# A change to a kernel

A Trainium2 kernel in Tile. Each change is traced through the code before it is run; then its result is given, and at the end why.

## The inputs

From the reference program:

~~~python
D_MODEL = 1024
BATCH = 1
SEQ = 512
DEPTH = 2
GRID_W = 64
CTX_LEN = 256
N_MIXERS = 3
EPS = 1e-6
N_HEADS = 16
N_KV_HEADS = 4
HEAD_DIM = D_MODEL // N_HEADS
Q_PER_KV = N_HEADS // N_KV_HEADS
QKV_DIM = (N_HEADS + 2 * N_KV_HEADS) * HEAD_DIM
ROPE_THETA = 10000.0
Q_BLOCK = 128
POOL_WINDOWS = (2, 4, 8, 16)
POOL_GROUP = D_MODEL // len(POOL_WINDOWS)
SSM_D_INNER = 2 * D_MODEL
SSM_HEAD_DIM = 64
SSM_HEADS = SSM_D_INNER // SSM_HEAD_DIM
SSM_GROUPS = 4
SSM_HPG = SSM_HEADS // SSM_GROUPS
SSM_STATE = 128
SSM_CONV = 4
SSM_CHUNK = 128
SSM_GN = SSM_GROUPS * SSM_STATE
SSM_CONV_DIM = SSM_D_INNER + 2 * SSM_GN
SSM_IN_DIM = SSM_D_INNER + SSM_CONV_DIM + 2 * SSM_HEADS
DT_MIN = 0.001
DT_MAX = 0.1
MOE_GROUPS = 4
MOE_EXPERTS_PER_GROUP = 8
MOE_EXPERTS = MOE_GROUPS * MOE_EXPERTS_PER_GROUP
MOE_TOPK = 2
MOE_HIDDEN = 512
MOE_BLOCK = 256
N_ATTN_LAYERS = (DEPTH + 2) // N_MIXERS
N_POOL_LAYERS = (DEPTH + 1) // N_MIXERS
N_SSM_LAYERS = DEPTH // N_MIXERS
~~~

The reference program's inputs, by name, type and shape:

~~~text
x: float32 [1, 512, 1024]
c: float32 [1, 1024]
ctx: float32 [1, 256, 1024]
c_ctx: float32 [1024]
w_ada: float32 [2, 1024, 6144]
b_ada: float32 [2, 6144]
norm_mix_g: float32 [2, 1024]
norm_ffn_g: float32 [2, 1024]
final_norm_g: float32 [1024]
attn_w_qkv: float32 [1, 1024, 1536]
attn_w_o: float32 [1, 1024, 1024]
attn_q_norm_g: float32 [1, 64]
attn_k_norm_g: float32 [1, 64]
pool_w: float32 [1, 4, 256, 256]
pool_scale: float32 [1, 1024]
ssm_w_in: float32 [0, 1024, 5184]
ssm_conv_w: float32 [0, 4, 3072]
ssm_conv_b: float32 [0, 3072]
ssm_dt_bias: float32 [0, 2, 32]
ssm_a_log: float32 [0, 2, 32]
ssm_d: float32 [0, 2, 32]
ssm_norm_g: float32 [0, 2048]
ssm_w_out: float32 [0, 2048, 1024]
moe_w_router_group: float32 [2, 1024, 4]
moe_w_router_expert: float32 [2, 1024, 32]
moe_w_gate_up: float32 [2, 32, 1024, 1024]
moe_w_down: float32 [2, 32, 512, 1024]
~~~

## The kernel

This version passes the check below. Parts that the changes do not touch are left out, as marked.

~~~python
from collections import deque
from contextlib import ExitStack
import numpy as np
import concourse.bass as bass
import concourse.tile as tile
from concourse import bacc, mybir
from concourse.bass import ds
from concourse.bass_utils import run_bass_kernel_spmd
F32 = mybir.dt.float32
F32R = mybir.dt.float32r
BF16 = mybir.dt.bfloat16
I32 = mybir.dt.int32
# ... lines 13 to 16 left out
D = 1024
KD = D // 128
SEQ = 512
NT = SEQ // 128
# ... lines 21 to 23 left out
HD = 64
# ... lines 25 to 47 left out
_C = {}
_off = 0
for _n, _w in (("ident", 128), ("iota", SEQ), ("tcol", NT), ("w8", EPG), ("w4", NG),
               ("edge", 4 * 16), ("tri", 128), ("cos", NT * HD), ("sin", NT * HD)):
    _C[_n] = (_off, _off + _w)
    _off += _w
NCONST = _off
def make_consts():
    c = np.zeros((128, NCONST), np.float32)
    def put(n, v):
        a, b = _C[n]
        c[:, a:b] = v
    p = np.arange(128)
    put("ident", np.eye(128))
    put("tri", p[:, None] < p[None, :])
# ... lines 63 to 69 left out
    nf = HD // 4
# ... lines 71 to 74 left out
    cs = np.repeat(np.cos(ang), 2, axis=1).reshape(NT, 128, HD).transpose(1, 0, 2)
    sn = np.sin(ang)
    sn = np.stack([-sn, sn], axis=-1).reshape(NT, 128, HD).transpose(1, 0, 2)
    put("cos", cs.reshape(128, -1))
    put("sin", sn.reshape(128, -1))
    return c
class Stream:
# ... lines 82 to 86 left out
    def add(self, src, shape, key=None):
        self.todo.append((src, shape, key))
    def fill(self, limit=None):
        if limit is not None:
            self.limit = limit
        while self.todo and self.out < self.limit:
            src, shape, key = self.todo.popleft()
            t = self.pool.tile(shape, F32, tag="s8", name="wt")
            for z, part in enumerate(src if isinstance(src, list) else [src]):
                self.nc.sync.dma_start(t[:, z] if isinstance(src, list) else t, part)
            self.ready.append((key, t))
            self.out += 1
    def get(self, *key):
        while True:
            for n, (k, t) in enumerate(self.ready):
                if not key or k == key:
                    del self.ready[n]
                    return t
            self.fill(max(self.limit, self.out + 1))
    def done(self, n=1):
        self.out -= n
        self.fill()
def bcast_rows(ap, n):
    return bass.AP(tensor=ap.tensor, offset=ap.offset, ap=[[0, 128], [1, n]])
# ... lines 111 to 116 left out
class Banks:
    def __init__(self, pool, bufs, names=None):
        self.pool, self.bufs, self.names = pool, bufs, names or {}
    def tile(self, shape, dt, tag=None, name=None, bufs=None):
        tag = self.names.get(tag, tag)
        return self.pool.tile(shape, dt, tag=tag, name=name, bufs=self.bufs[tag])
class Fixed:
    def __init__(self, banks):
        self.tiles = {t: [banks.tile([128, 512], F32, tag=t, name="f" + t) for _ in range(n)] for t, n in banks.bufs.items()}
        self.n = dict.fromkeys(self.tiles, 0)
    def tile(self, shape, dt, tag=None, name=None, bufs=None):
        self.n[tag] += 1
        return self.tiles[tag][self.n[tag] % len(self.tiles[tag])]
class Kernel:
    def __init__(self, tc, a, out, stop=None):
        self.tc, self.nc, self.a, self.out, self.stop = tc, tc.nc, a, out, stop
    def build(self):
        tc, nc, a = self.tc, self.nc, self.a
        with ExitStack() as es:
            self.es = es
            pool = lambda s, name, bufs=1, **k: s.enter_context(tc.tile_pool(name=name, bufs=bufs, **k))
            self.pool = pool
            self.cp = pool(es, "const")
            self.dp = pool(es, "dram", space=bass.MemoryType.DRAM)
            self.sm = pool(es, "small", 2)
# ... lines 142 to 149 left out
            with ExitStack() as sm:
                self.mp = pool(sm, "moe", 1)
                self.pm = Banks(pool(sm, "psmoe", 1, space=PSUM),
                                {"g": 1, "u": 1, "t": 1, "y": 2, "ga": 1, "c": 2}, {"tr": "y", "lg": "ga"})
# ... lines 154 to 166 left out
    def load_x(self):
        self.xt = [self.big([128, 2, D], F32, "x") for _ in range(2)]
# ... lines 169 to 172 left out
    def load_consts(self):
        nc, a, cp = self.nc, self.a, self.cp
        ca = _C["edge"][1]
        self.cst = cp.tile([128, ca], F32, name="cst")
        rows = self.rowsA = cp.tile([96, 128], F32, name="rowsA")
        nc.sync.dma_start(self.cst[:, :128], a["consts"][:, :128])
        for i, n in enumerate(("c", "c_ctx")):
            nc.sync.dma_start(rows[8 * i:8 * i + 8], a[n].rearrange("(k p) -> k p", p=128))
        self.xc = self.big([128, NC_, D], F32, "xc")
# ... lines 182 to 184 left out
        nc.sync.dma_start(rows[48:96], a["b_ada"][0].rearrange("(k p) -> k p", p=128))
        g = lambda n: self.cst[:, _C[n][0]:_C[n][1]]
        self.ident, self.iota = g("ident"), g("iota")
        self.tcol, self.w8, self.w4, self.edge = g("tcol"), g("w8"), g("w4"), g("edge")
        self.tri_b = cp.tile([128, 128], BF16, name="tri_b")
        self.ones_b = cp.tile([128, 128], BF16, name="ones_b")
        nc.vector.memset(self.ones_b, 1.0)
        self.ones = cp.tile([128, 32], F32, name="ones")
        nc.vector.memset(self.ones, 1.0)
        self.cols = cp.tile([128, 144], F32, name="cols")
        self.AB = {}
        self.AB2 = {}
        self.gates = cp.tile([128, 512], F32, name="gates")
        nc.gpsimd.memset(self.gates, 0.0)
    def gate_biases(self, i, queue):
        for h, m in enumerate((2, 5)):
            queue.dma_start(self.gates[64 * h:64 * h + 64].rearrange("(j c) n -> j c n", c=32)[:, 0],
                              self.a["b_ada"][i, m * D:(m + 1) * D].rearrange("(j n) -> j n", j=2))
    def load_late_consts(self):
        n = self.cst.shape[1]
        self.nc.sync.dma_start(self.cst[:, 128:], self.a["consts"][:, 128:n])
    def plan_stream(self):
        a = self.a
        st = self.st = Stream(self.nc, self.s8)
        def ada(i, b, ks=range(KD)):
            for k in ks:
                st.add(a["w_ada"][i][k * 128:(k + 1) * 128, b * 2048:(b + 1) * 2048], [128, 2048], ("ada", i, b, k))
        def qkv(n):
            for h in range(2):
                st.add(a["attn_w_qkv"][h * 512:(h + 1) * 512, n * 512:(n + 1) * 512].rearrange("(k p) n -> p k n", p=128),
                       [128, 4, 512], ("qkv", n, h))
        def ada_half(z):
            for q in range(4):
                rows = a["w_ada"][0][q * 256:(q + 1) * 256, :2048].rearrange("(s p) (m h n) -> s p m h n", s=2, m=2, h=2)
                st.add([rows[s, :, :, z] for s in range(2)], [128, 2, 2, 512], ("ada0", z, q))
# ... lines 220 to 228 stand in the diff
        ada(0, 2)
        ada(1, 0)
        def out(n, h):
            st.add(a["attn_w_o"][:, 4 * h:4 * h + 4, n * 512:(n + 1) * 512], [128, 4, 512], ("out", n, h))
        ada(1, 1, [0])
        out(0, 0)
        ada(1, 1, [1])
        out(0, 1)
        ada(1, 1, [2])
        out(1, 0)
        out(1, 1)
        ada(1, 1, range(3, KD))
        def up(i, p):
            if p in ENDS:
                for k in range(KD):
                    st.add([rows2(a["moe_w_gate_up"][i, e], k // 2)[:, k % 2] for e in (2 * p, 2 * p + 1)], [128, 2, D])
                return
            for q in range(4):
                for e in (2 * p, 2 * p + 1):
                    st.add(rows2(a["moe_w_gate_up"][i, e], q), [128, 2, D])
        def down(i, p):
# ... lines 250 to 253 left out
                               [128, 2, 2, 512])
                return
            for q in range(2):
                for e in (2 * p, 2 * p + 1):
                    st.add(rows2(a["moe_w_down"][i, e], q), [128, 2, D])
        for i in range(2):
            for p in range(NPAIR):
                up(i, p)
                down(i, p)
            if i == 0:
                ada(1, 2)
    def cond_columns(self, ps):
        nc = self.nc
        nc.scalar.activation(self.rowsA[0:16], self.rowsA[0:16], AF.Silu)
        p = ps.tile([128, 512], F32, tag="tr", name="pc")
        nc.tensor.transpose(p[:, :96], self.rowsA, self.ident[:96, :96])
        nc.vector.tensor_copy(self.cols[:, :96], p[:, :96])
        self.cond = self.cp.tile([128, KD, 32], F32, name="cond")
# ... lines 272 to 307 stand in the diff
        self.ada_ib = i, b
        self.ada_ps = ps.tile([128, 512], F32, tag=tag, name="ada_ps")
        self.ada_k = 0
    def ada_part(self):
        nc = self.nc
        k, j = divmod(self.ada_k, 4)
        if j == 0:
            self.ada_w = self.st.get("ada", *self.ada_ib, k)
        nc.tensor.matmul(self.ada_ps[32 * j:32 * j + 32], self.cond[:, k], self.ada_w[:, j * 512:(j + 1) * 512],
                         start=(k == 0), stop=(k == KD - 1), tile_position=(0, 32 * j))
        if j == 3:
            self.st.done()
        self.ada_k += 1
        if self.ada_k == 4 * KD:
            self.ada_rows = self.sm.tile([128, 512], F32, name="ada_rows", bufs=1)
            nc.vector.tensor_copy(self.ada_rows, self.ada_ps)
    def ada_sums(self, i, b, other=()):
# ... lines 325 to 327 left out
        for k in range(KD):
            w = self.st.get("ada", i, b, k)
            for j in range(4):
                q = slice(j * 512, (j + 1) * 512)
                if k in other:
                    nc.scalar.activation(w[:, q] if k else acc[:, q], w[:, q], AF.Copy, scale=self.cond[:, k, 0:1])
                    if k:
                        nc.gpsimd.tensor_tensor(acc[:, q], acc[:, q], w[:, q], op=ALU.add)
                elif k == 0:
                    nc.vector.tensor_scalar(acc[:, q], w[:, q], self.cond[:, k, 0:1], None, op0=ALU.mult)
                else:
                    nc.vector.scalar_tensor_tensor(acc[:, q], w[:, q], self.cond[:, k, 0:1], acc[:, q], op0=ALU.mult, op1=ALU.add)
                if j == 3:
                    self.st.done()
                yield
    def ada_sums2(self, i, b):
# ... lines 344 to 346 left out
        for k in range(KD):
            w = self.st.get("ada", i, b, k)
            u, v = slice(0, ADA_CUT), slice(ADA_CUT, 2048)
            if k:
                nc.vector.scalar_tensor_tensor(acc[:, u], w[:, u], self.cond[:, k, 0:1], acc[:, u], op0=ALU.mult, op1=ALU.add)
                nc.scalar.activation(w[:, v], w[:, v], AF.Copy, scale=self.cond[:, k, 0:1])
                nc.gpsimd.tensor_tensor(acc[:, v], acc[:, v], w[:, v], op=ALU.add)
            else:
                nc.vector.tensor_scalar(acc[:, u], w[:, u], self.cond[:, k, 0:1], None, op0=ALU.mult)
                nc.scalar.activation(acc[:, v], w[:, v], AF.Copy, scale=self.cond[:, k, 0:1])
            self.st.done()
            yield
    def ada_total(self, i, b, no_dve=False):
        nc = self.nc
        p = self.bank("tr")
        acc = self.acc.popleft()
        for j in range(4):
            nc.tensor.matmul(p[32 * j:32 * j + 32], self.ones, acc[:, j * 512:(j + 1) * 512], start=True, stop=True,
                             tile_position=(0, 32 * j))
        rows = self.sm.tile([128, 512], F32, name="ada_rows", bufs=1)
        (nc.scalar.copy if no_dve else nc.vector.tensor_copy)(rows, p)
        return lambda: self.ada_place(i, b, rows, self.ps3, no_dve=no_dve)
    def ada_some(self, n):
        for _ in range(n):
            k = next(self.ada, None)
            if k is None:
                return
            if k == 0:
                self.ada_begin(self.ps, 0, 1)
# ... lines 376 to 379 left out
            if k == 4 * KD:
                self.ada_end(self.ps3)
    def ada_end(self, ps, tag="tr"):
        self.ada_place(*self.ada_ib, self.ada_rows, ps, tag)
    def ada_place(self, i, b, rows, ps, tag="tr", no_dve=False):
        nc = self.nc
        eng = nc.gpsimd if no_dve else nc.vector
        if b:
            q = slice(64 * (b - 1), 64 * b)
            eng.tensor_tensor(self.gates[q], self.gates[q], rows[q], op=ALU.add)
        p = ps.tile([128, 512], F32, tag=tag, name="pa")
        pv = p.rearrange("p (n j c) -> p n j c", n=4, c=32)
        for n in range(4):
            nc.tensor.transpose(p[:, n * 128:(n + 1) * 128], rows[:, n * 128:(n + 1) * 128], self.ident)
        gains = {1: self.cols[:, 16 + 8 * i:24 + 8 * i], 4: self.cols[:, 32 + 8 * i:40 + 8 * i]}
        tv = lambda z: z.rearrange("p (j n) -> p n j", j=2)
        for m in (2 * b, 2 * b + 1):
            if m in (2, 5):
                continue
            t = self.cp.tile([128, KD], F32, name=f"mod{i}{m}")
            j0 = 2 * (m % 2)
            bias = self.cols[:, 48 + 48 * i + 8 * m:56 + 48 * i + 8 * m]
            src = pv[:, :, j0:j0 + 2, 0]
            if no_dve:
                nc.scalar.copy(tv(t), src)
                src = tv(t)
            eng.tensor_tensor(tv(t), src, tv(bias), op=ALU.add)
# ... lines 407 to 409 left out
    def row_bcast(self, bank, m, g, eng=None):
        nc = self.nc
        for h in range(2):
            j = (0 if m == 2 else 2) + h
            p = bank("tr")
            nc.tensor.matmul(p, self.ident[:, 32 * j:32 * j + 1].to_broadcast([128, 128]), self.gates, start=True, stop=True)
            (nc.scalar.copy if eng is nc.scalar else nc.vector.tensor_copy)(g[:, h * 512:(h + 1) * 512], p)
    def rstd_steps(self, r, ss, first, name):
        nc, sm, n = self.nc, self.sm, r.shape[1]
        v, t = (sm.tile([128, n], F32, name=name + z) for z in "vt")
        nc.vector.scalar_tensor_tensor(v, ss, 1.0 / D, first, op0=ALU.mult, op1=ALU.add)
# ... lines 421 to 428 left out
    def rstd_of(self, ss, n, d, name, fill=None):
        nc, sm = self.nc, self.sm
        v = sm.tile([128, n], F32, name=name + "v")
        nc.vector.tensor_scalar(v, ss, 1.0 / d, EPS, op0=ALU.mult, op1=ALU.add)
        r = sm.tile([128, n], F32, name=name + "r")
        nc.scalar.activation(r, v, AF.Sqrt)
        if fill:
            fill()
        nc.vector.reciprocal(r, r)
        t = sm.tile([128, n], F32, name=name + "t")
        nc.vector.tensor_mul(t, r, r)
        nc.vector.tensor_mul(t, t, v)
        nc.vector.tensor_scalar(t, t, -0.5, 1.5, op0=ALU.mult, op1=ALU.add)
        nc.vector.tensor_mul(r, r, t)
        return r
    def sumsq(self, xs, outs):
        nc = self.nc
        ss = self.sm.tile([128, len(xs)], F32, name="ss")
        for j, x in enumerate(xs):
            junk = outs[j]
            if j % 2 == 0:
                nc.scalar.activation(junk, x, AF.Square, accum_out=ss[:, j:j + 1])
            else:
                nc.vector.scalar_tensor_tensor(junk, x, 1.0, x, op0=ALU.mult, op1=ALU.mult, accum_out=ss[:, j:j + 1])
        return ss
    def big(self, shape, dt, name):
        return self.s8.tile(shape, dt, tag="s8", name=name)
    def split(self, w, hi, lo, eng=None):
        self.nc.scalar.activation(hi, w, AF.Copy)
        (eng or self.nc.vector).tensor_tensor(lo, w, hi.bitcast(F32), op=ALU.subtract)
    def weight_parts(self, *key, engs=(None,)):
        whl, steps = {}, []
        def step(h, k):
            if k == 0:
                w = self.st.get(*key, h)
                for part in range(2):
                    whl[part, h] = self.big([128, 4, 512], F32R, "whl")
                whl[h] = w
            self.split(whl[h][:, k], whl[0, h][:, k], whl[1, h][:, k], engs[k % len(engs)])
            if k == 3:
                self.st.done()
        return whl, deque(lambda h=h, k=k: step(h, k) for h in range(2) for k in range(4))
    def matmul3(self, p, lhs, whl, ks=range(KD)):
        for k in ks:
            for n, (pa, pb) in enumerate(((0, 0), (0, 1), (1, 0))):
                self.nc.tensor.matmul(p, lhs(pa, k), whl[pb, k // 4][:, k % 4], start=(k + n == 0), stop=(k == KD - 1 and n == 2))
    def attention_layer(self, sa):
# ... lines 476 to 480 left out
        self.ps = Banks(pool(sa, "psA", 1, space=PSUM), {"o": 1, "ada": 1}, {"lg": "ada"})
        with ExitStack() as s1:
            self.ps3 = Banks(pool(s1, "psP", 1, space=PSUM), {"mm": 4, "tr": 2})
            self.project(s1)
        self.ps3 = Banks(pool(sa, "psS", 1, space=PSUM), {"S": 2, "PT": 2}, {"tr": "PT"})
        with ExitStack() as s2:
            self.pp = pool(s2, "P", 2)
            self.attend()
        self.yp = pool(sa, "y", 4)
        self.norm_attended()
    def project(self, s1):
        nc, a, st, pool, sm, ps, ps3 = self.nc, self.a, self.st, self.pool, self.sm, self.ps, self.ps3
        ap = self.ap
        tp = pool(s1, "tmpA", 1)
        rest = self.big([128, 6 * NT * HD + 256], F32, "rest")
        rope = rest[:, 128:128 + 2 * NT * HD].rearrange("p (a t d) -> p a t d", a=2, d=HD)
        rows1 = rest[:48, 128 + 2 * NT * HD:256 + 2 * NT * HD]
        tabs = {n: rest[:, 256 + z * NT * HD:256 + (z + 2) * NT * HD].rearrange("p (a t d) -> p a t d", a=2, d=HD)
                for z, n in ((2, "q"), (4, "k"))}
        gq = ap.tile([128, 2, HD], F32, name="gq")
        ident_r = ap.tile([128, 128], F32R, name="ident_r")
# ... lines 502 to 516 stand in the diff
        xnj = lambda j: xn[j // 2][:, j % 2]
        def square(js, n, eng, ss):
            x, o = self.xc[:, js[n] - NT] if js[n] >= NT else self.x(js[n]), xnj(js[n])
            if eng is nc.scalar:
                nc.scalar.activation(o, x, AF.Square, accum_out=ss[:, n:n + 1])
            else:
                nc.vector.scalar_tensor_tensor(o, x, 1.0, x, op0=ALU.mult, op1=ALU.mult, accum_out=ss[:, n:n + 1])
        def scale(js, n, eng, r):
            x, o = self.xc[:, js[n] - NT] if js[n] >= NT else self.x(js[n]), xnj(js[n])
            if eng is nc.scalar:
# ... lines 527 to 532 stand in the diff
        square(js, 1, nc.vector, ss)
        r = self.rstd_of(ss, 2, D, "n2")
        scale(js, 0, nc.vector, r)
        scale(js, 1, nc.scalar, r)
        hT, ph = {}, {}
        def h_turn(cond, k):
            j0, n = ((0, NT), (NT, NC_))[cond]
            if cond == 0:
                p = ps3.tile([128, 512], F32, tag="tr", name="ph")
            else:
                if k % 2 == 0:
                    ph["c"] = ps3.tile([128, 512], F32, tag="mm" if k < 4 else "tr", name="ph")
                p = ph["c"][:, (k % 2) * 256:(k % 2 + 1) * 256]
            for j in range(n):
                nc.tensor.transpose(p[:, j * 128:(j + 1) * 128], xnj(j0 + j)[:, k * 128:(k + 1) * 128], self.ident)
            ph[cond, k] = p
        def h_make(cond, k):
            tg = f"q{k % 3 + 1}"
            h32 = tp.tile([128, 512], F32, tag=tg, bufs=2, name="h32")
            if cond == 0:
                if k % 4 == 0:
                    for part in range(2):
                        hT[part, k // 4] = self.big([128, 4, SEQ], F32R, "hT")
                hi, lo = (hT[z, k // 4][:, k % 4] for z in range(2))
            else:
                hi, lo = (hT[z, 2][:, k:k + 2].rearrange("p k t -> p (k t)") for z in range(2))
            w = 512 // (1 + cond)
            for z in range(1 + cond):
# ... lines 561 to 587 stand in the diff
            if j < NT:
                self.matmul3(p, lambda z, k: hT[z, k // 4][:, k % 4, j * 128:(j + 1) * 128], whl, ks)
            else:
                self.matmul3(p, lambda z, k: hT[z, 2][:, k, (j - NT) * 128:(j - NT + 1) * 128], whl, ks)
            return p
        def turned(ch, j, p, meanwhile):
            nh, tab = (8, tabs["q"]) if ch < 2 else (NKV, tabs["k"])
            w = nh * HD
            sq = tp.tile([128, 512], F32, tag="q2", name="sq", bufs=2)
            nc.scalar.activation(sq[:, :w], p[:, :w], AF.Square)
            placed()
            if self.v is None:
                self.v = self.big([128, NT + NC_, NKV * HD], F32, "v")
            if ch == 2:
                nc.scalar.activation(self.v[:, j], p[:, 256:512], AF.Copy)
            ss = sm.tile([128, nh], F32, name=f"ssh{nh}")
            nc.vector.tensor_reduce(ss, heads(sq[:, :w]), axis=AX, op=ALU.add)
            r = self.rstd_of(ss, nh, HD, f"h{nh}", meanwhile)
            q1 = tp.tile([128, 8, HD], F32, name="q1", bufs=2)[:, :nh]
            nc.vector.tensor_tensor(q1, heads(p[:, :w]), r[:, :, None].to_broadcast([128, nh, HD]), op=ALU.mult)
            if j >= NT:
                nc.vector.tensor_tensor(q1, q1, gq[:, 1][:, None, :].to_broadcast([128, nh, HD]), op=ALU.mult)
                return ch, j, q1, None
            q2 = tp.tile([128, 8, HD], F32, name="q2", bufs=2)[:, :nh]
            for e in range(2):
                nc.gpsimd.tensor_tensor(q2[:, :, e::2], q1[:, :, 1 - e::2],
                                        tab[:, 1, j, e::2][:, None, :].to_broadcast([128, nh, HD // 2]), op=ALU.mult)
            q3 = tp.tile([128, 8, HD], F32, name="q3", bufs=2)[:, :nh]
            nc.vector.tensor_tensor(q3, q1, tab[:, 0, j][:, None, :].to_broadcast([128, nh, HD]), op=ALU.mult)
            return ch, j, q3, q2
        def parted(ch, j, q3, q2, eng=nc.vector):
            if q2 is not None:
                q = q3 if eng is nc.vector else rest[:, 128:128 + 8 * HD].rearrange("p (h d) -> p h d", d=HD)
                eng.tensor_tensor(q, q3, q2, op=ALU.add)
                q3 = q
            hl = ap.tile([128, 8, 2, HD], F32R, name="hl")
            if eng is nc.gpsimd:
                eng.tensor_copy(hl[:, :, 0], q3)
                eng.tensor_tensor(hl[:, :, 1], q3, hl[:, :, 0].bitcast(F32), op=ALU.subtract)
            elif ch < 2:
                self.split(q3, hl[:, :, 0], hl[:, :, 1])
            else:
                self.split(q3[:, :, None, :].to_broadcast([128, NKV, 2, HD]), hl[:, :NKV], hl[:, NKV:])
            return ch, j, hl
        def place(ch, j, hl):
            tok = slice(j * 128, (j + 1) * 128)
            if self.kT is None:
                self.kT = [self.big([128, 2, NKEY], F32R, "kT") for _ in range(4)]
            if ch < 2 and j == 0:
                self.qT[ch] = [self.big([128, 4, SEQ], F32R, "qT") for _ in range(2)]
            for h4 in range(2):
                pt = self.ps3.tile([128, 512], F32R, tag="tr", name="pqt")
                for h in range(4):
                    nc.tensor.transpose(pt[:, h * 128:(h + 1) * 128], hl[:, 4 * h4 + h].rearrange("p a d -> p (a d)"), ident_r)
                if ch < 2:
                    later.append((self.qT[ch][h4][:, :, tok], pt.rearrange("p (h t) -> p h t", h=4)))
                else:
                    for kp in range(2):
                        later.append((self.kT[2 * kp + h4][:, :, tok],
                                      pt[:, kp * 256:(kp + 1) * 256].rearrange("p (h t) -> p h t", h=2)))
        later = []
# ... lines 649 to 666 stand in the diff
            def meanwhile():
                if n - 2 in P2:
                    P3[n - 2] = parted(*P2.pop(n - 2))
                if work:
                    work.popleft()()
            if n - 1 in P1:
                P2[n - 1] = turned(*P1.pop(n - 1), meanwhile)
            else:
                meanwhile()
            if work:
                work.popleft()()
# ... lines 678 to 690 stand in the diff
            h_turn(1, k)
        half[4] = product(*seq[4], whl, ps.tile([128, 512], F32, tag="o", name="pmm"), range(4))
        work.popleft()()
        for k in (4, 6):
            h_make(1, k)
            work.popleft()()
        work.popleft()()
        nxt, work = self.weight_parts("qkv", 0)
        for n, (ch, j) in enumerate(seq):
            if n in (6, 10):
                while work:
                    work.popleft()()
                whl, (nxt, work) = nxt, self.weight_parts("qkv", 1) if n < 10 else (None, deque())
            P1[n] = ch, j, product(ch, j, whl, half[n], range(4, KD)) if n in half else product(ch, j, whl)
            if n < 2:
                for k in (4 + 2 * n, 5 + 2 * n):
# ... lines 707 to 714 stand in the diff
        N = len(seq)
        self.ada_some(16)
        others(N, None)
        placed()
        hl = parted(*P2.pop(N - 1), nc.gpsimd)
        self.last = lambda: (place(*hl), placed())
        nc.scalar.activation(sm.tile([128, 1], F32, name="warm", bufs=1), self.ones[:, 0:1], AF.Exp)
        self.ada_some(ADA_FIRST)
    def attend(self):
        nc, st, sm, ps, ps3 = self.nc, self.st, self.sm, self.ps, self.ps3
        NK = NT + NC_
        steps = [(kp, qt, gp, kvl) for kp in range(2) for qt in range(NT) for gp in range(2) for kvl in range(2)]
        P, pT, o, S, mx, total, R, over = {}, {}, {}, {}, {}, {}, {}, []
        def scores(n):
            kp, qt, gp, kvl = steps[n]
            P[n] = self.pp.tile([128, 2, NKEY], F32, name="P")
            for g in range(2):
                s = S[n, g] = ps3.tile([128, 1024], F32, tag="S", name="S")
# ... lines 733 to 736 left out
                m = mx[n, g] = sm.tile([128, 1], F32, name="mx", bufs=4)
                nc.vector.tensor_reduce(m, s[:, :NKEY], axis=AX, op=ALU.max, negate=True)
        def expo(n):
            _, _, gp, kvl = steps[n]
            if n % 4 == 0:
                total[n // 4] = sm.tile([128, 4, 2], F32, name="total")
# ... lines 743 to 745 left out
        def turn(n, c2):
            if c2 == 0:
                pT[n] = self.big([128, NK, 256], F32, "pT")
            pt = ps3.tile([128, 2, 256], F32, tag="PT", name="PT")
            for cc in range(2):
                for g in range(2):
                    c = 2 * c2 + cc
                    nc.tensor.transpose(pt[:, cc, g * 128:(g + 1) * 128], P[n][:, g, c * 128:(c + 1) * 128], self.ident)
            return pT[n][:, 2 * c2:2 * c2 + 2], pt
        def values(n, cs):
            kp, qt, gp, _ = steps[n]
            if gp == 0 and cs[0] == 0:
                o[n // 4] = ps.tile([128, 512], F32, tag=("o", "ada")[n // 4 % 2], name="o")
            for c in cs:
                for kvl in range(2):
                    nc.tensor.matmul(o[n // 4][64 * kvl:64 * kvl + 64, gp * 256:(gp + 1) * 256],
                                     self.v[:, c, (2 * kp + kvl) * HD:(2 * kp + kvl + 1) * HD], pT[n - 1 + kvl][:, c],
                                     start=(c == 0), stop=(c == NK - 1), tile_position=(0, 64 * kvl))
# ... lines 764 to 771 left out
        def inverse(q):
# ... lines 773 to 775 left out
            nc.gpsimd.tensor_copy(t[:, 0].rearrange("p (g e d) -> p g e d", g=4, e=2), s[:, :, :, None].to_broadcast([128, 4, 2, HD]))
            R[q] = t
        def turn_inverse(q):
            t = R[q]
            r = ps.tile([128, 512], F32, tag=("ada", "o")[q % 2], name="r")
            for g in range(4):
                nc.tensor.transpose(r[:, g * 128:(g + 1) * 128], t[:, 0, g * 128:(g + 1) * 128], self.ident)
            nc.scalar.copy(t[:, 1], r)
        self.ssh = [sm.tile([128, NT], F32, name=f"ssx{h}", bufs=1) for h in range(2)]
# ... lines 785 to 790 left out
        for n in range(N + 3):
# ... lines 792 to 810 left out
            if 0 < n <= N:
                d = turn(n - 1, 2)
                (nc.vector.tensor_copy if n % 2 else nc.scalar.copy)(*d)
# ... lines 814 to 820 left out
            if n == N - 9:
                w1, work = self.weight_parts("out", 0, engs=(nc.gpsimd,))
            if N - 9 < n < N:
                st.limit = 2
                work.popleft()()
# ... lines 826 to 837 left out
            if n == N - 1:
                self.load_x()
                w2, work = self.weight_parts("out", 1, engs=(nc.gpsimd,))
            if n >= N - 1:
                out[n - N + 1] = self.out_product(n - N + 1, w1)
            if n >= N:
                self.out_add(0, n - N, out.pop(n - N))
                half_square(n - N)
                for _ in range(3):
                    if work:
                        work.popleft()()
# ... lines 849 to 851 left out
    def norm_attended(self):
        nc, st, sm = self.nc, self.st, self.sm
        w2, out, half_square, sums = self.attended
        st.fill(8)
# ... lines 856 to 861 left out
        for j in range(NT):
            self.out_add(1, j, self.out_product(j, w2))
            if j == 1:
                st.fill(10)
# ... lines 866 to 873 left out
            ss = sm.tile([128, 1], F32, name="ss1")
            nc.vector.tensor_add(ss, self.ssh[0][:, j:j + 1], self.ssh[1][:, j:j + 1])
            r.append(self.rstd_of(ss, 1, D, f"n1{j}"))
# ... lines 877 to 880 left out
        st.fill(12)
# ... lines 882 to 885 left out
        self.split_norm(3, r[3], self.big([128, D], F32, "y3"))
# ... lines 887 to 890 left out
    def bank(self, tag):
        return (self.ps if tag == "lg" else self.ps3).tile([128, 512], F32, tag=tag, name="pb")
    def prepare_out(self):
        self.gw = self.big([128, 2, D], F32, "gw")
        self.nc.sync.dma_start(self.gw[:, 0], bass.AP(tensor=self.row.tensor, offset=self.row.offset, ap=[[0, 128], [1, D]]))
# ... lines 896 to 898 left out
    def out_product(self, j, whl):
        p = self.ps3.tile([128, 512], F32, tag="S", name="po")
        self.matmul3(p, lambda z, k: self.ohl[k // 4, j // 2][:, z, k % 4, j % 2 * 128:(j % 2 + 1) * 128], whl)
        return p
    def out_add(self, n, j, p):
        nc = self.nc
        sl = slice(n * 512, (n + 1) * 512)
# ... lines 906 to 908 left out
    def router(self, i, dst):
        nc = self.nc
        A, B = self.AB[i, 4, 0], self.AB[i, 3, 0]
        p = self.bank("tr")
        self.wr = lambda k: dst[:, k * (NG + NE):k * (NG + NE) + 128]
        for k in range(KD):
            nc.tensor.matmul(p[:, :128], B[:, k:k + 1].to_broadcast([128, 128]), self.wr(k), start=(k == 0), stop=(k == KD - 1))
        m = p[:, 128:128 + 2 * KD].rearrange("p (z q k) -> p z k q", z=2, k=2)
        for z, t in enumerate((A, B)):
            for k in range(2):
                for c in range(2):
                    nc.tensor.matmul(m[64 * c:64 * c + 64, z, k], self.ident[:, k::2], t[:, c::2], start=True, stop=True,
                                     tile_position=(0, 64 * c))
        self.AB2[i] = self.cp.tile([128, 2 * KD], F32, name=f"mod2{i}")
        nc.vector.tensor_copy(self.AB2[i], p[:, 128:128 + 2 * KD])
        self.bw = self.sm.tile([128, NG + NE], F32, name="bw", bufs=1)
        nc.vector.tensor_copy(self.bw, p[:, :NG + NE])
        w = dst[:, :KD * (NG + NE)].rearrange("p (k n) -> p k n", n=NG + NE)
        nc.vector.tensor_tensor(w, w, A[:, :, None].to_broadcast([128, KD, NG + NE]), op=ALU.mult)
    def norm_begin(self):
        self.parts = [[], []]
        self.L = self.sm.tile([128, NT, NG + NE], F32, name="L", bufs=1)
        self.lg = self.bank("lg")
    def split_norm(self, j, r, y=None):
        nc = self.nc
        if j % 2 == 0:
            for z in range(2):
                self.parts[z].append(self.big([128, 2, D], F32R, "xnp"))
        hi, lo = (self.parts[z][j // 2][:, j % 2] for z in range(2))
        nc.scalar.activation(in_two(hi), by_two(self.x(j)), AF.Copy, scale=r)
        if y is None:
            for k in range(2):
                nc.vector.scalar_tensor_tensor(in_two(lo)[:, :, k], by_two(self.x(j))[:, :, k], r, in_two(hi.bitcast(F32))[:, :, k],
                                               op0=ALU.mult, op1=ALU.subtract)
        else:
            nc.scalar.activation(in_two(y), by_two(self.x(j)), AF.Copy, scale=r)
            nc.gpsimd.tensor_tensor(lo, y, hi.bitcast(F32), op=ALU.subtract)
    def turn_half(self, j, h, eng=None):
        nc = self.nc
        p = self.bank("tr")
        for k in range(4):
            nc.tensor.transpose(p[:, k * 128:(k + 1) * 128], self.x(j)[:, (4 * h + k) * 128:(4 * h + k + 1) * 128], self.ident)
        t = self.yp.tile([128, 512], F32, name="xT", bufs=3)
        nc.scalar.copy(t, p)
# ... lines 953 to 961 left out
    def route(self):
        nc, mp, pm, v = self.nc, self.mp, self.pm, self.nc.vector
        t = lambda shape, name, dt=F32: mp.tile([128] + shape, dt, name="r_" + name)
        b = lambda z, n: z.unsqueeze(len(z.shape)).to_broadcast(list(z.shape) + [n])
# ... lines 966 to 990 left out
        def spread(to, of):
            v.tensor_tensor(to.rearrange("p j (g e) -> p j g e", g=NG), of[:, :, None, :].to_broadcast([128, NT, NG, EPG]), b(og, EPG),
# ... lines 993 to 998 left out
        for j in range(NT + 1):
            for z in range(min(j + 1, NT)):
                nc.tensor.matmul(pr[:, j * NE:(j + 1) * NE], self.tri_b if z == j else self.ones_b, M[:, z],
# ... lines 1002 to 1011 left out
    def shares(self):
# ... lines 1013 to 1016 left out
        v.tensor_tensor(pg, G, self.m4[:, :, None].to_broadcast([128, NT, NG]), op=ALU.subtract)
# ... lines 1018 to 1030 left out
        whl = t([2, 2, NT], "whl", F32R)
        v.tensor_copy(whl[:, 0], w)
        v.tensor_tensor(whl[:, 1], w, whl[:, 0].bitcast(F32), op=ALU.subtract)
        return whl
    def slots(self):
# ... lines 1036 to 1038 left out
        oh, rk, whl = self.oh, self.rk, self.shares()
# ... lines 1040 to 1077 left out
    def up(self, xe, off, weights, after=lambda k: None):
# ... lines 1079 to 1100 left out
    def down(self, aT, weights, w, gf, after=lambda k: None):
        nc, mp, pm = self.nc, self.mp, self.pm
        py = [pm.tile([128, 512], F32, tag="y", name="py") for _ in range(2)]
# ... lines 1104 to 1128 left out
            p = pm.tile([128, 512], F32, tag=tags[j % len(tags)], name="pc")
# ... lines 1130 to 1134 left out
    def last_down(self, aT, w, gf, inv, after):
        nc, mp, pm, st = self.nc, self.mp, self.pm, self.st
        ss = [self.sm.tile([128, NT], F32, name=f"sq{h}") for h in range(2)]
        P = self.scatter(inv)
        py = [pm.tile([128, 512], F32, tag="y", name="py") for _ in range(2)]
# ... lines 1140 to 1150 left out
        def added(h, then=None):
            ps = [pm.tile([128, 512], F32, tag=t, name="pc") for t in ("c", "g", "c", "u")]
# ... lines 1153 to 1185 left out
    def overflow(self, i, gf):
# ... lines 1187 to 1193 left out
        with tc.For_i(CAP, n, CAP):
            nc.vector.tensor_scalar(rko, rko, -float(CAP), None, op0=ALU.add)
            whl = self.shares()
# ... lines 1197 to 1244 left out
        nc, st = self.nc, self.st
# ... lines 1246 to 1319 left out
    def scaled(self, norms, outs):
        nc = self.nc
        engs = nc.vector, None, nc.vector, nc.gpsimd
# ... lines 1323 to 1327 left out
    def pool_layer(self, norms):
        nc, mp, pm, st, sm, pw = self.nc, self.mp, self.pm, self.st, self.sm, self.pw
# ... lines 1330 to 1332 left out
        def ada(n):
# ... lines 1334 to 1337 left out
        PAD = 16
# ... lines 1339 to 1350 left out
        def sums(k, ab, eng):
# ... lines 1352 to 1354 left out
            w, lo, hi = 2, 1, SEQ + 2 * PAD
            while w < WINDOWS[g]:
                o = w // 2
                eng.tensor_tensor(other[:, lo + o:hi - o], c[:, lo:hi - 2 * o], c[:, lo + 2 * o:hi], op=ALU.add)
                c, other, w, lo, hi = other, c, 2 * w, lo + o, hi - o
# ... lines 1360 to 1367 left out
        def project(g):
            ps = []
# ... lines 1370 to 1377 left out
        ss = sm.tile([128, NT, 4], F32, name="ss16")
# ... lines 1379 to 1443 left out
        st4 = sm.tile([128, NT], F32, name="ss4")
        nc.vector.tensor_reduce(st4, ss, axis=AX, op=ALU.add)
# ... lines 1446 to 1511 left out
~~~

## The check

Each version is built for the chip and then run in the instruction-level simulator with its race detector on. The run must end, and the outputs must be finite and agree with the reference within bounds. A version can fail by a data race, a semaphore race, a deadlock, NaN or inf, wrong values, a read of memory that it has not written, or a refusal by the build. The simulator fills memory that was never written with NaN and refuses most reads of bytes that still belong to an earlier tile. Tile gives a tile its slot at its first write; tiles of one tag take their slots in the order in which the code first writes them, while other ready work may be reordered; a deadlock over slots is found when the kernel is built.

## Change 1, to the kernel above

~~~diff
--- before.py
+++ after.py
@@ -220,9 +220,10 @@
         def qkv_half(n, h):
             st.add(a["attn_w_qkv"][h * 512:(h + 1) * 512, n * 512:(n + 1) * 512].rearrange("(k p) n -> p k n", p=128),
                    [128, 4, 512], ("qkv", n, h))
+        qkv_half(2, 0)
         for z in range(2):
             ada_half(z)
-            qkv_half(2, z)
+        qkv_half(2, 1)
         qkv(0)
         qkv(1)
         ada(0, 1)
@@ -272,36 +273,39 @@
         nc.vector.memset(self.cond, 0.0)
         for c in range(2):
             nc.vector.tensor_copy(self.cond[:, :, c], self.cols[:, 8 * c:8 * c + 8])
-    def first_half(self, z):
+    def first_part(self, z, q):
+        nc = self.nc
+        if q == 0:
+            self.first_ps = self.ps.tile([128, 512], F32, tag="ada", name="ada_ps")
+        w = self.st.get("ada0", z, q)
+        for s in range(2):
+            for m in range(2):
+                j = 2 * m + s
+                nc.tensor.matmul(self.first_ps[32 * j:32 * j + 32], self.cond[:, 2 * q + s], w[:, s, m], start=(q == 0),
+                                 stop=(q == 3), tile_position=(0, 32 * j))
+        self.st.done()
+        if q == 3:
+            self.first_rows = self.sm.tile([128, 512], F32, name="ada_rows", bufs=1)
+            nc.vector.tensor_copy(self.first_rows[:, :256], self.first_ps[:, :256])
+            nc.scalar.copy(self.first_rows[:, 256:], self.first_ps[:, 256:])
+    def first_turned(self, z):
         nc = self.nc
         if z == 0:
-            self.first_ps = self.ps.tile([128, 512], F32, tag="ada", name="ada_ps")
-            self.first_rows = self.sm.tile([128, 512], F32, name="ada_rows", bufs=1)
-            nc.gpsimd.memset(self.first_rows, 0.0)
-        for q in range(4):
-            w = self.st.get("ada0", z, q)
-            for s in range(2):
-                for m in range(2):
-                    j = 2 * m + z
-                    nc.tensor.matmul(self.first_ps[32 * j:32 * j + 32], self.cond[:, 2 * q + s], w[:, s, m], start=(q + s == 0),
-                                     stop=(q == 3 and s == 1), tile_position=(0, 32 * j))
-            self.st.done()
-        for m, copy in ((0, nc.vector.tensor_copy), (1, nc.scalar.copy)):
-            j = slice(32 * (2 * m + z), 32 * (2 * m + z) + 32)
-            copy(self.first_rows[j], self.first_ps[j])
-    def first_turned(self, z):
-        nc = self.nc
+            self.pairs = self.cp.tile([128, 2, 2], F32, name="pairs")
+            v = self.ident.rearrange("p (m s c) -> p m s c", m=2, s=2)
+            nc.vector.tensor_tensor(self.pairs, v[:, :, 0, :2], v[:, :, 1, :2], op=ALU.add)
         p = self.ps3.tile([128, 512], F32, tag="tr", name="pa")
-        pv = p.rearrange("p (n j c) -> p n j c", n=4, c=32)
+        pv = p[:, :16].rearrange("p (n m c) -> p n m c", n=4, m=2)
         for n in range(4):
-            nc.tensor.transpose(p[:, n * 128:(n + 1) * 128], self.first_rows[:, n * 128:(n + 1) * 128], self.ident)
+            nc.tensor.matmul(p[:, 4 * n:4 * n + 4], self.first_rows[:, n * 128:(n + 1) * 128], self.pairs.rearrange("p m c -> p (m c)"),
+                             start=True, stop=True)
         h = slice(4 * z, 4 * z + 4)
         for cond in (1, 0):
             for m in range(2):
                 if z == 0:
                     self.AB[0, m, cond] = self.cp.tile([128, KD], F32, name=f"mod0{m}{cond}")
                 t = self.AB[0, m, cond][:, h]
-                nc.vector.tensor_tensor(t, pv[:, :, 2 * m + z, cond], self.cols[:, 48 + 8 * m:56 + 8 * m][:, h], op=ALU.add)
+                nc.vector.tensor_tensor(t, pv[:, :, m, cond], self.cols[:, 48 + 8 * m:56 + 8 * m][:, h], op=ALU.add)
                 if m:
                     nc.vector.scalar_tensor_tensor(t, t, 1.0, self.cols[:, 16:24][:, h], op0=ALU.add, op1=ALU.mult)
     def ada_begin(self, ps, i, b, tag="ada"):
@@ -502,15 +506,14 @@
         nc.vector.tensor_copy(ident_r, self.ident)
         self.acc = deque()
         self.ada = iter(range(4 * KD + 1))
-        st.fill(4)
         self.load_x()
+        nc.sync.dma_start(rest[:, :128 + 2 * NT * HD], a["consts"][:, _C["tri"][0]:_C["sin"][1]])
+        nc.sync.dma_start(rows1, a["b_ada"][1].rearrange("(k p) -> k p", p=128))
+        for i, n in enumerate(("attn_q_norm_g", "attn_k_norm_g")):
+            nc.sync.dma_start(gq[:, i], bcast_rows(a[n], HD))
         st.fill(10)
         st.limit = 3
-        nc.sync.dma_start(rest[:, :128 + 2 * NT * HD], a["consts"][:, _C["tri"][0]:_C["sin"][1]])
-        nc.sync.dma_start(rows1, a["b_ada"][1].rearrange("(k p) -> k p", p=128))
         self.gate_biases(0, nc.sync)
-        for i, n in enumerate(("attn_q_norm_g", "attn_k_norm_g")):
-            nc.sync.dma_start(gq[:, i], bcast_rows(a[n], HD))
         self.load_late_consts()
         self.cond_columns(ps3)
         xn = [self.big([128, 2, D], F32, "xn") for _ in range(3)]
@@ -527,6 +530,18 @@
                 nc.scalar.activation(o, x, AF.Copy, scale=r[:, n:n + 1])
             else:
                 eng.tensor_scalar(o, x, r[:, n:n + 1], 0.0, op0=ALU.mult, op1=ALU.add)
+        def make_tabs():
+            nc.gpsimd.tensor_copy(self.tri_b, rest[:, :128])
+            p = ps3.tile([128, 512], F32, tag="tr", name="pc")
+            nc.tensor.transpose(p[:, :48], rows1, self.ident[:48, :48])
+            nc.vector.tensor_copy(self.cols[:, 96:], p[:, :48])
+            nc.gpsimd.tensor_scalar(gq[:, 0], gq[:, 0], HD ** -0.5, 0.0, op0=ALU.mult, op1=ALU.add)
+            for i, n in ((1, "k"), (0, "q")):
+                tcs = tabs[n]
+                nc.gpsimd.tensor_tensor(tcs[:, 0], rope[:, 0], gq[:, i][:, None, :].to_broadcast([128, NT, HD]), op=ALU.mult)
+                for e in range(2):
+                    nc.gpsimd.tensor_tensor(tcs[:, 1, :, e::2], rope[:, 1, :, e::2],
+                                            gq[:, i, 1 - e::2][:, None, :].to_broadcast([128, NT, HD // 2]), op=ALU.mult)
         js = (4, 5)
         ss = sm.tile([128, 2], F32, name="ss2")
         square(js, 0, nc.scalar, ss)
@@ -561,27 +576,26 @@
                 A, B = (self.AB[0, m, cond][:, k + z:k + z + 1] for m in (1, 0))
                 nc.scalar.activation(h32[:, z * w:(z + 1) * w], ph.pop((cond, k + z)), AF.Identity, bias=B, scale=A)
             nc.vector.tensor_copy(hi, h32)
-            (nc.vector if k % 4 < 2 else nc.gpsimd).tensor_tensor(lo, h32, hi.bitcast(F32), op=ALU.subtract)
+            nc.vector.tensor_tensor(lo, h32, hi.bitcast(F32), op=ALU.subtract)
+        js = range(NT)
+        ss = sm.tile([128, NT], F32, name="ss4")
+        for j in range(NT):
+            square(js, j, (nc.scalar, nc.vector)[j % 2], ss)
         for k in range(4):
             h_turn(1, k)
+        r = self.rstd_of(ss, NT, D, "n4")
+        for j, eng in enumerate((nc.scalar, nc.vector, nc.vector, nc.scalar)):
+            scale(js, j, eng, r)
         for part in range(2):
             hT[part, 2] = self.big([128, KD, CTX], F32R, "hTc")
-        js = range(NT)
-        ss = sm.tile([128, NT], F32, name="ss4")
-        self.first_half(0)
-        square(js, 0, nc.scalar, ss)
-        self.first_turned(0)
-        h_make(1, 0)
-        h_make(1, 2)
-        whl, work = self.weight_parts("qkv", 2, engs=(nc.vector, nc.gpsimd))
-        square(js, 1, nc.vector, ss)
-        square(js, 2, nc.scalar, ss)
+        whl, work = self.weight_parts("qkv", 2)
         for _ in range(4):
             work.popleft()()
-        square(js, 3, nc.vector, ss)
-        r = self.rstd_of(ss, NT, D, "n4")
-        for j, eng in enumerate((nc.scalar, nc.gpsimd, nc.vector, nc.gpsimd)):
-            scale(js, j, eng, r)
+        make_tabs()
+        for k in range(2):
+            h_turn(0, k)
+        for q in range(4):
+            self.first_part(0, q)
         heads = lambda z: z.rearrange("p (h d) -> p h d", d=HD)
         def product(ch, j, whl, p=None, ks=range(KD)):
             p = p or self.ps3.tile([128, 512], F32, tag="mm", name="pmm")
@@ -649,18 +663,6 @@
         def placed():
             while later:
                 nc.scalar.activation(*later.pop(0), AF.Copy)
-        def make_tabs():
-            nc.gpsimd.tensor_copy(self.tri_b, rest[:, :128])
-            p = ps3.tile([128, 512], F32, tag="tr", name="pc")
-            nc.tensor.transpose(p[:, :48], rows1, self.ident[:48, :48])
-            nc.vector.tensor_copy(self.cols[:, 96:], p[:, :48])
-            nc.gpsimd.tensor_scalar(gq[:, 0], gq[:, 0], HD ** -0.5, 0.0, op0=ALU.mult, op1=ALU.add)
-            for i, n in ((1, "k"), (0, "q")):
-                tcs = tabs[n]
-                nc.gpsimd.tensor_tensor(tcs[:, 0], rope[:, 0], gq[:, i][:, None, :].to_broadcast([128, NT, HD]), op=ALU.mult)
-                for e in range(2):
-                    nc.gpsimd.tensor_tensor(tcs[:, 1, :, e::2], rope[:, 1, :, e::2],
-                                            gq[:, i, 1 - e::2][:, None, :].to_broadcast([128, NT, HD // 2]), op=ALU.mult)
         seq = [(2, 4), (2, 5)] + [(ch, j) for ch in (2, 0, 1) for j in range(NT)]
         P1, P2, P3 = {}, {}, {}
         def others(n, work):
@@ -678,13 +680,21 @@
             while P3:
                 place(*P3.pop(min(P3)))
         half = {}
-        for n in range(2):
-            half[n] = product(*seq[n], whl, ks=range(4))
-        for k in range(4):
+        self.first_turned(0)
+        h_make(1, 0)
+        h_make(1, 2)
+        for k in range(2):
+            h_make(0, k)
+        half[0] = product(*seq[0], whl, ks=range(4))
+        for k in range(2, 4):
             h_turn(0, k)
             h_make(0, k)
+        half[1] = product(*seq[1], whl, ks=range(4))
+        self.first_part(1, 0)
+        self.first_part(1, 1)
         half[2] = product(*seq[2], whl, ks=range(4))
-        self.first_half(1)
+        self.first_part(1, 2)
+        self.first_part(1, 3)
         half[3] = product(*seq[3], whl, ks=range(4))
         self.first_turned(1)
         for k in range(4, KD):
@@ -707,8 +717,6 @@
                     h_turn(0, k)
                 for k in (4 + 2 * n, 5 + 2 * n):
                     h_make(0, k)
-            if n == 1:
-                make_tabs()
             for m in (n - 1,) if n < 5 else (4, 5) if n == 5 else (n,):
                 if m >= 0:
                     others(m, work if n > 1 else None)
~~~

### Trace

1. Hunks in order.
 - Stream plan: `qkv_half(2, 0)` moves ahead of the eight ada0 tiles and `qkv_half(2, 1)` behind them (tag "s8").
 - `first_half` becomes `first_part(z, q)`: psum tag "ada" and the small tile `ada_rows`, with groups j = 2m+s.
 - `first_turned`: four matmuls against a new const tile `pairs`, psum tag "tr", 16 columns.
 - Loads: `st.fill(4)` goes; the consts, `rows1` and `gq` DMAs move before `st.fill(10)`.
 - `make_tabs` moves up, with one "tr" tile and `cols[:, 96:]`.
 - `h_make`: the `lo` subtract is always on Vector.
 - Square, scale, weight parts, `make_tabs()`, `h_turn(0, 0..1)` and `first_part(0, 0..3)` are placed before the products.
 - Later hunk: `first_turned(0)`, `h_make(1, 0)`, `h_make(1, 2)`, `h_make(0, 0..1)`, then products between turns and parts.
 - The old `make_tabs()` call at n == 1 is removed.

2. Stream order. `st.fill(10)` takes ten entries: qkv(2,0), ada0 z=0 q=0..3, ada0 z=1 q=0..3, qkv(2,1). Every later `get` of these finds its key in `ready`, since `get` searches by key. `weight_parts("qkv", 2)` gets half 0 first, and four pops reach k == 3, so `st.done()` lowers `out` to 9. The four parts of z=0 lower it to 5. With `st.limit = 3` no refill occurs until `out` is below 3. The bufs count of tag "s8" is in omitted lines, so its total cannot be formed.

3. Arithmetic of `first_part`. `ada_half` views rows as `(s p) (m h n)`, so w[:, s, m] holds rows of block k = 2q+s and columns m*1024 + z*512 + n. The lhsT is `self.cond[:, 2 * q + s]`, shape [128, 32], matching k. Output partitions 32j..32j+31 with j = 2m+s: the (m,s) pairs give j = 0, 2, 1, 3. Each quadrant has one group over q = 0..3, with start at q == 0 and stop at q == 3. Can the four starts in one bank clear each other? The Trainium skill's PSUM page states that a starting matmul clears the bank only on the quadrants that it writes, so the groups are independent.

4. `pairs` and the sum over s. `v[:, :, 0, :2] + v[:, :, 1, :2]` gives a one at partitions 64m+c and 64m+32+c in column (m,c). The matmul out[n, (m,c)] = sum over p of rows[p, n] * pairs[p, (m,c)] therefore adds the s=0 and s=1 rows. `pv = p[:, :16]` viewed as (n=4, m=2, c) has c = 2, and `pv[:, :, m, cond]` is [128, 4], equal to `t`. All 128 rows of `first_rows` are written by the two column-half copies. The unused 30 rows per quadrant are finite because `cond` is memset to 0. The removed memset of `first_rows` is therefore not needed. Each of the four matmuls has start=True on its own four columns and nothing accumulates afterwards; the values are right.

5. `make_tabs` earlier. It reads `rest`, `rows1` and `gq`, all loaded by DMAs traced earlier, and `self.ident`, loaded in `load_consts`. The names `tabs`, `rope` and `rows1` are bound above it; `heads` is not used in it. The Python order is sound. Its "tr" tile is released once `cols[:, 96:]` is copied.

6. The "tr" tag. Its bank count is `{"mm": 4, "tr": 2}`, so two slots; with "o" and "ada" that is all eight banks. A [128, 512] fp32 tile is one bank. The tiles of "tr" are written in code order as follows:
 - `cond_columns`: pc, freed by its copy.
 - `make_tabs`: pc, freed by its copy.
 - `h_turn(0, 0)`: cond == 0 takes `ps3.tile([128, 512], F32, tag="tr", name="ph")`.
 - `h_turn(0, 1)`: the same, the second slot.
 - `first_turned(0)`: `p = self.ps3.tile([128, 512], F32, tag="tr", name="pa")`.
 The `h_turn(1, 0..3)` calls use "mm" (k < 4), two tiles, and take no "tr" slot.

7. Does a slot come free before pa is written? The ph tiles are stored by `ph[cond, k] = p`, and their only reader is `nc.scalar.activation(h32[...], ph.pop((cond, k + z)), AF.Identity, bias=B, scale=A)` in `h_make(0, 0)` and `h_make(0, 1)`. A tile is released only after all its accessors. That activation takes A and B from `self.AB[0, m, cond]` with cond = 0, columns 0 and 1.

8. Who writes those columns? For z == 0, `first_turned(0)` creates `self.AB[0, m, 0]` and writes `t = self.AB[0, m, cond][:, 0:4]` from `pv`, a view of pa. No earlier printed line writes them. The chain is: pa's first matmul needs a "tr" slot; both are held by ph(0,0) and ph(0,1); their release needs `h_make(0, 0)` or `h_make(0, 1)`; each needs AB; AB needs pa. The cycle is closed.

9. Could reordering avoid it? Tiles of one tag are first written in code order, so pa cannot take a slot ahead of ph(0,1). An earlier "tr" tile does not help, since both pc tiles only make room for the two ph tiles. In the passing code the first `h_turn(0, k)` calls came after `first_half(0)` and `first_turned(0)`, and each was followed at once by its `h_make(0, k)`, which left room; here two turns precede `first_turned(0)`.

10. Remaining places.
 - "mm": the two `h_turn(1, …)` tiles are freed by `h_make(1, 0)` and `h_make(1, 2)` before `half[2]` needs a third or fourth slot; four slots suffice.
 - "ada": `first_part(1, 0)` reuses the one bank after both copies of z=0 read it, with no cycle.
 - `ada_rows` has bufs=1; z=1's tile is first written after `first_turned(0)` has read z=0's.
 - `first_turned(1)` finds "tr" free by the code order, since the k = 2, 3 turns are each followed by `h_make`.
 - The Vector and Scalar copies of `first_ps` touch one bank × quadrant, a collision if concurrent; Tile orders same-bank accesses of two engines.

11. Weighing. The arithmetic, names and stream keys hold. The two-slot "tr" tag meets three tiles with a circular need, on every schedule, and the build's slot allocation would find it before any simulated value. Forecast: deadlock over the "tr" slots, with `first_turned(0)` waiting for a bank that only `h_make(0, 0..1)` can free.

Verdict before the run: it deadlocks (chance of passing: 3 in 100).

### Result

The version deadlocked.

~~~text
DeadlockException: Deadlock detected!
Tile pa_253 (needed by I-254, InstMatmult from kernel.py::300) is waiting for a slot of tag 'tr' of pool 'psP' (bufs=2); all of that tag's slots are held by ph_221, ph_226.
If the tiles on a line above must be live at the same time, raise bufs= for their tag or give some of them another tag.
  line 1517, in kernel: nc = program(a)
  line 1512, in program: with tile.TileContext(nc) as tc:
~~~

## Trying a fix

Steps 6 to 9 found this fault: pa_253 is the tile of `first_turned(0)`, and ph_221 and ph_226 are the tiles of `h_turn(0, 0)` and `h_turn(0, 1)`, holding both "tr" slots (bufs=2). Only the z == 0 tile needs another tag; "mm" has room there.

~~~diff
--- before.py
+++ after.py
@@ -295,5 +295,5 @@
             v = self.ident.rearrange("p (m s c) -> p m s c", m=2, s=2)
             nc.vector.tensor_tensor(self.pairs, v[:, :, 0, :2], v[:, :, 1, :2], op=ALU.add)
-        p = self.ps3.tile([128, 512], F32, tag="tr", name="pa")
+        p = self.ps3.tile([128, 512], F32, tag="tr" if z else "mm", name="pa")
         pv = p[:, :16].rearrange("p (n m c) -> p n m c", n=4, m=2)
         for n in range(4):
~~~

The two `h_turn(1, …)` tiles hold two of the four "mm" slots, so pa takes a third without waiting and `half[0]` the fourth. Reading pa and `h_make(1, 0)` and `h_make(1, 2)` free three slots for `half[1]` to `half[3]`. At z == 1 pa stays in "tr", since those products fill "mm". The bank total stays eight. The remaining risk is a fault hidden behind the deadlock, such as "s8" slots, whose count is left out, or a race. Chance of passing: 87 in 100.

The patched version passed the check.

The pass confirms that the loop over the "tr" slots is gone and that no second fault lay behind it in the check; the patched version was not run on a chip. The patch cures the fault: the early turns stay, and the z == 0 pa borrows an "mm" slot. It gives up one free bank there, so `half[1]`, now the fifth tile of that tag, waits for a release. No other printed place needs mending.

## Why change 1 failed

Tiles of one tag are first written in code order, by the stated rule of the check, so a tile whose results the slot holders' readers need must come before those holders fill every slot of the tag, unless it takes another tag or the tag has more slots. Before the change `first_turned(0)` stood ahead of every `h_turn(0, k)`, and each of the first turns was followed at once by its `h_make`, so pa never waited on them.

On a chip. The build stops while the instructions are being ordered, so no program exists and nothing reaches a chip.

The trace in hindsight. The forecast was right. Steps 6 to 8 decided it, counting two "tr" slots against ph, ph and pa and closing the loop through `self.AB`.

Step 10 is false on "before `half[2]` needs a third or fourth slot". In the failing code the two cond-1 ph tiles take the first and second "mm" slots, `half[0]` the third and `half[1]` the fourth; `half[2]` is the fifth tile and needs a released slot. The clearance still holds, because `h_make(1, 0)` and `h_make(1, 2)` precede it in the code.

Step 2 left the "s8" total open; the patched version, which differs only in pa's tag, settles that doubt by passing.

Step 1 is false in that `qkv_half(2, 1)` moves: in the old plan it already came after all eight ada0 tiles, and only `qkv_half(2, 0)` changes its place. The order in step 2 is right.

To carry over. When a change moves the filling of tiles ahead of a step that computes something their readers need, count the tiles of that tag live until the readers run, including any tile the computing step itself takes from the tag.
